# A change to a kernel

A Trainium2 kernel in raw Bass. Each change is traced through the code before it is run; then its result is given, and at the end why.

## The inputs

From the reference program:

~~~python
D_MODEL = 2048
BATCH = 1
SEQ = 256
DEPTH = 1
D_MIX = D_MODEL
D_SSD = D_MIX // 2
SSD_HEAD_DIM = 64
SSD_HEADS = D_SSD // SSD_HEAD_DIM
SSD_GROUPS = 2
SSD_HEADS_PER_GROUP = SSD_HEADS // SSD_GROUPS
SSD_STATE = 128
SSD_CONV = 5
SSD_CHUNK = 128
SSD_CONV_DIM = D_SSD + 2 * SSD_GROUPS * SSD_STATE
D_POOL = D_MIX - D_SSD
POOL_WINDOWS = (2, 4, 8, 16)
POOL_GROUPS = len(POOL_WINDOWS)
POOL_GROUP_DIM = D_POOL // POOL_GROUPS
D_IN_PROJ = D_SSD + SSD_CONV_DIM + 2 * SSD_HEADS + D_POOL
D_FF = 5632
FFN_CONV = 3
D_PLE = 256
EPS = 1e-6
F32 = jnp.float32
DEPTH_2 = 2
N_MIXERS = 2
N_FOX_LAYERS = (DEPTH_2 + 1) // 2
N_RET_LAYERS = DEPTH_2 // 2
FOX_HEAD_DIM = 128
FOX_HEADS = D_MODEL // FOX_HEAD_DIM
FOX_WIDTH = FOX_HEADS * FOX_HEAD_DIM
FOX_BLOCK = 128
FOX_IN_COLS = 4 * FOX_WIDTH + FOX_HEADS
RET_QK_DIM = 256
RET_HEADS = D_MODEL // RET_QK_DIM
RET_V_DIM = 2 * RET_QK_DIM
RET_QK_WIDTH = RET_HEADS * RET_QK_DIM
RET_V_WIDTH = RET_HEADS * RET_V_DIM
RET_CHUNK = 128
def setup_inputs(seed=0):
    out = dict(first_inputs(seed))
    for name, value in second_inputs(seed + 1).items():
        if name != "x":
            out[name + "_2"] = value
    return out
def setup_inputs(seed=0):
    import zlib
    import numpy as np
    out = dict(_drawn_inputs(seed))
    spreads = {}
    factors = {'mix_norm_pre': 2.675,
     'mix_norm_post': 3.727,
     'ssd_conv_b': 3.243,
     'ssd_norm': 5.015,
     'ffn_norm_pre': 3.505,
     'ffn_norm_post': 4.981,
     'ffn_conv_b': 5.13,
     'ple_norm_pre': 8.0,
     'ple_norm_post': 5.334,
     'fox_q_gain_2': 8.0,
     'fox_k_gain_2': 8.0,
     'ssd_d': 4.978}
    for name, (base, spread) in spreads.items():
        noise = np.random.default_rng([zlib.crc32(name.encode()), seed]).standard_normal(out[name].shape)
        drawn = base * np.exp(spread * noise) if base else spread * noise
        out[name] = __import__('jax').numpy.asarray(drawn.astype(out[name].dtype))
    for name, factor in factors.items():
        out[name] = (out[name] * factor).astype(out[name].dtype)
    return out
~~~

## The kernel

This version passes the check below. Parts that the changes do not touch are left out, as marked.

~~~python
from contextlib import ExitStack
import numpy as np
import concourse.bass as bass
from concourse import mybir
F32 = mybir.dt.float32
FR = mybir.dt.float32r
ALU = mybir.AluOpType
ACT = mybir.ActivationFunctionType
AX = mybir.AxisListType.X
T = 256
D = 2048
KT = D // 128
FF = 5632
FT = FF // 128
NRAW = 5
NHL = 5
AHEAD = 4
ALPHA = 4.0 ** 0.25
NEG = -1.0e30
PCOL = {}
_at = 0
for _name, _n in (("mix_pre", 16), ("mix_post", 16), ("ffn_pre", 16), ("ffn_post", 16), ("ple_pre", 16),
                  ("ple_post", 16), ("conv_w", 60), ("conv_b", 12), ("ssd_d", 8), ("ssd_norm", 8),
                  ("pool_scale", 8), ("fconv_w", 132), ("fconv_b", 44), ("q_gain", 1), ("k_gain", 1),
                  ("ln_g", 32), ("ln_b", 32), ("dt_bias", 32), ("a_log", 32), ("b_f", 16)):
    PCOL[_name] = _at
    _at += _n
# ... lines 28 to 34 stand in the diff
NCON = _at
def shape_constants():
    i = np.arange(128)
    up = (i[:, None] <= i[None, :]).astype(np.float32)
    lo = (i[:, None] >= i[None, :]).astype(np.float32)
# ... lines 40 to 52 stand in the diff
    t = np.arange(T)
    for g, k in enumerate((2, 4, 8, 16)):
        n = np.clip(t + k - k // 2, 0, T) - np.clip(t - k // 2, 0, T)
        cnt[g] = np.float32(1) / n.astype(np.float32)
    rcnt = np.broadcast_to(cnt.reshape(1, 4 * T), (128, 4 * T))
    lg = np.log1p(-np.exp2(-5.0 - np.arange(8, dtype=np.float64)))
    diff = (t[None, :] - t[:, None]).astype(np.float64)
    dec = np.where(diff[None] >= 0, np.exp(np.maximum(diff, 0)[None] * lg[:, None, None]), 0.0) / 16.0
    dec = np.concatenate([dec[:, 0:128, :], dec[:, 128:256, 128:256]], axis=2).astype(np.float32)
    return np.ascontiguousarray(con), np.ascontiguousarray(rcnt), np.ascontiguousarray(dec)
def weight_plan():
    plan = []
    def turned(name, col, ks, cols=256):
        return [(name, col, k0, n, cols) for k0, n in ks]
    full = [(k, 4) for k in range(0, 16, 4)]
    nat = [(k, 2) for k in range(0, 16, 2)]
    def two_first(name, ks, last):
        a, b = turned(name, 0, ks), turned(name, 256, ks)
        n = len(ks) - last
        out = a[:n] + b[:n] + a[n:] + b[n:]
        for c in range(512, D, 256):
            out += turned(name, c, ks)
        return out
    for c in (2048, 2304, 1024, 1280, 1536, 1792):
        plan += turned("w_in", c, full)
        if c == 1024:
            plan.append(("w_in", 2560, 0, 16, 32))
    for g in range(4):
        plan += turned("w_in", 2592 + 256 * g, full)
        if g > 1:
            plan.append((f"pool{g - 2}", 0, 0, 2, 256))
    for c in (0, 256, 512, 768):
        plan += turned("w_in", c, full)
        if c < 512:
            plan.append((f"pool{2 + c // 256}", 0, 0, 2, 256))
# ... lines 88 to 94 left out
    for c in range(0, D, 256):
        plan.append(("w_ple", c, 0, 2, 256))
    for c in range(0, D, 256):
        plan += turned("w_ple_gate", c, full)
    for g in range(4):
# ... lines 100 to 103 left out
        if g == 0:
            plan.append(("fox_w_in", 4 * D, 0, 16, 16))
# ... lines 106 to 123 left out
def block_kernel(nc, a, out):
# ... lines 125 to 129 left out
    with ExitStack() as ctx:
# ... lines 131 to 134 left out
        wlo = [sb(f"wlo{i}", [128, 1024], FR) for i in range(NHL)]
        hT = sb("hT", [128, KT, T])
        xa = sb("xa", [128, KT, 2 * T], FR)
        xb = sb("xb", [128, 24, 2 * T], FR)
        S1 = sb("S1", [128, 16, T])
        S2 = sb("S2", [128, 16, T])
        par = sb("par", [128, NPAR])
        con = sb("con", [128, NCON])
        X = sb("X", [128, 1632])
        rs = sb("rs", [128, T])
        rs2 = sb("rs2", [128, T])
        rsn = sb("rsn", [128, 2])
        acc = sb("acc", [128, T])
        sq = sb("sq", [128, 2, T])
        ev = sb("ev", [128, 6, T])
        sm = sb("sm", [128, 520])
        hot = sb("hot", [16, 16], FR)
        rows = sb("rows", [16, 2, 2 * T], FR)
        rowf = S2[0:16, 8:10, :]
        bank = [ctx.enter_context(nc.psum_tensor(f"bank{i}", [128, 512], F32)) for i in range(8)]
        def pc(name, j=0, n=1):
# ... lines 156 to 162 stand in the diff
        for i in range(NRAW):
            sems[f"raw{i}"] = ctx.enter_context(nc.semaphore(f"s_raw{i}"))
        queue = {n: [] for n in ("pe", "act", "dve", "pool", "sp")}
        count = dict.fromkeys(sems, 0)
        def put(engine, fn, waits, mark=True):
            if mark:
                count[engine] += 1
            queue[engine].append((waits, fn, engine if mark else None, 1))
            return (engine, count[engine])
        def dma(sem, dst, src, waits=()):
            count[sem] += 16
            queue["sp"].append((waits, lambda e: e.dma_start(dst, src), sem, 16))
            return (sem, count[sem])
        def pe(fn, *waits):
            return put("pe", fn, waits)
        def pe_(fn, *waits):
            return put("pe", fn, waits, False)
        def act(fn, *waits):
            return put("act", fn, waits)
        def dve(fn, *waits):
            return put("dve", fn, waits)
        def pool(fn, *waits):
            return put("pool", fn, waits)
        def mm(o, l, r, start, stop=False):
            return lambda e: e.matmul(o, l, r, start=start, stop=stop, skip_group_check=True)
        def tt(o, x, y, op):
            return lambda e: e.tensor_tensor(o, x, y, op)
        def stt(o, x, s, y, op0, op1):
            return lambda e: e.scalar_tensor_tensor(out=o, in0=x, scalar=s, in1=y, op0=op0, op1=op1)
        def ts(o, x, s1, s2, op0, op1=None):
            if op1 is None:
                return lambda e: e.tensor_scalar(o, x, s1, None, op0)
            return lambda e: e.tensor_scalar(o, x, s1, s2, op0, op1)
        def fn(o, x, f, **kw):
            return lambda e: e.activation(o, x, f, **kw)
# ... lines 198 to 202 left out
        def load_piece(i):
            name, col, k0, n, cols = plan[i]
            src = mats[name][k0 * 128:(k0 + n) * 128, col:col + cols].rearrange("(k p) c -> p k c", p=128)
            dst = raw[i % NRAW][:, 0:n * cols].rearrange("p (k c) -> p k c", c=cols)
            waits = split[i - NRAW] if i >= NRAW else ()
            landed[i] = dma(f"raw{i % NRAW}", dst, src, waits)
        def split_piece(i):
# ... lines 210 to 213 left out
            hi = act(fn(h, r, ACT.Copy), landed[i], *free)
            lo = dve(tt(l, r, f32(h), ALU.subtract), landed[i], hi, *free)
            split[i] = (hi, lo)
        state = {"load": 0, "split": 0, "use": 0, "late": 0}
        late = []
        def load_ahead(n=None):
            while state["load"] < min(state["split"] + NRAW if n is None else n, len(plan)):
                if state["load"] >= NRAW and split[state["load"] - NRAW] is None:
# ... lines 222 to 224 left out
        def ahead(n=None):
            for i in range(state["split"], min(state["use"] + AHEAD + 1 if n is None else n, len(plan))):
# ... lines 227 to 229 left out
        def later(n, f):
            state["late"] += 1
            late.append((state["use"] + n, state["late"], f))
# ... lines 233 to 246 left out
        def take(kind):
            base = 0 if kind == "w" else 4
            n = next(base + (turn[kind] + q) % 4 for q in range(4) if freed[base + (turn[kind] + q) % 4] is not None)
            turn[kind] = n - base + 1
            w = freed[n]
            freed[n] = None
            return n, w
        def give(n, *marks):
            freed[n] = marks
        open_banks = {}
        def use(operand, ready, done=None, first=True, last=True, one_half=False):
# ... lines 258 to 264 left out
            if first:
                open_banks[name, col] = [take("w") for _ in range(tiles)]
# ... lines 267 to 322 left out
        def turned(cols, done):
            def narrow_done(j, b, m):
# ... lines 325 to 328 left out
                def turn():
                    b, free = take("x")
                    for t in range(2):
                        m = pe(lambda e, t=t: e.transpose(bank[b][:, cols * t:cols * t + cols], y[:, 128 * t:128 * t + 128],
                                                          ident[0:cols, 0:cols]), m1, con_in, *free)
# ... lines 334 to 337 left out
        def split_tile(dst, x, *waits, scale=None):
            if scale is None:
                hi = act(fn(dst[:, 0:T], x, ACT.Copy), *waits)
                return dve(tt(dst[:, T:2 * T], x, f32(dst[:, 0:T]), ALU.subtract), hi, *waits)
            hi = act(fn(dst[:, 0:T], x, ACT.Copy, scale=scale), *waits)
            return dve(stt(dst[:, T:2 * T], x, scale, f32(dst[:, 0:T]), ALU.mult, ALU.subtract), hi, *waits)
        class Squares:
# ... lines 345 to 348 left out
            def add(self, x, *waits, last=False):
                s = Squares.n % 2
                Squares.n += 1
                m = act(fn(sq[:, s, :], x, ACT.Square), *waits, *Squares.sq_free[s])
                if last:
                    self.rest.append((s, m))
                    return m
                self.add_square(sq[:, s, :], m)
# ... lines 357 to 365 left out
        def root(dst, width, eps, mark, rest=()):
            b, free = take("x")
            m = pe(mm(bank[b][:, 0:T], ones, acc[:, :], True, not rest), mark, *free, con_in)
            last_acc[0] = (m,)
            for s, ready in rest:
                m = pe(mm(bank[b][:, 0:T], ones, sq[:, s, :], False, (s, ready) == rest[-1]), ready)
                Squares.sq_free[s] = (m,)
            return root_of(dst, b, m, width, eps)
        def root_of(dst, b, m, width, eps):
            m = act(fn(dst[:, :], bank[b][:, 0:T], ACT.Sqrt, scale=1.0 / width, bias=eps_ap(eps)), m, *rs_free[id(dst)], eps_in)
# ... lines 376 to 380 left out
        for q in range(4):
            x_in.append(dma(f"x{q}", hT[:, 4 * q:4 * q + 4, :], x_view[:, 4 * q:4 * q + 4, :]))
            load_ahead(q + 1)
        con_in = dma("con", con[:, :], a["con"])
        EPS = {1e-6: sm[:, 516:517], 1e-5: sm[:, 517:518], 128e-6: sm[:, 518:519]}
        def eps_ap(v):
            return EPS[v]
        dve(lambda e: e.memset(sm[:, 516:517], 1e-6))
        dve(lambda e: e.memset(sm[:, 518:519], 128e-6))
        eps_in = dve(lambda e: e.memset(sm[:, 517:518], 1e-5))
        xa_in = [None] * KT
        for j in range(KT):
            xa_in[j] = split_tile(xa[:, j, :], hT[:, j, :], x_in[j // 4], par_in, scale=pc("mix_pre", j))
            if j % 4 == 3:
                ahead(1 + j // 4)
        def squares_while(at, ready, factor):
            sqs = Squares(*last_acc[0])
            def two(j):
                def f():
                    for i in (j, j + 1):
                        at["sq"] = act(fn(S1[:, i, :], hT[:, i, :], ACT.Square), ready(i))
                        sqs.add_square(S1[:, i, :], at["sq"])
                return f
            later(1, lambda: steps(*[two(j) for j in range(0, KT, 2)], lambda: None, lambda: factor(sqs.mark)))
        hot_in = act(fn(hot[:, :], ident[0:16, 0:16], ACT.Copy), con_in)
        mix = {}
        def mix_factor(ready):
            b, free = take("x")
            for t in range(2):
                m = pe(mm(bank[b][:, t:t + 1], acc[:, 128 * t:128 * t + 128], ones[:, 0:1], True, True), ready, con_in, *free)
            m = act(fn(rsn[:, :], bank[b][:, 0:2], ACT.Sqrt, scale=1.0 / D, bias=eps_ap(1e-6)), m, eps_in)
            give(b, m)
            mix["rsn"] = dve(lambda e: e.reciprocal(rsn[:, :], rsn[:, :]), m)
            mix["rs"] = root(rs, D, 1e-6, ready)
        squares_while(mix, lambda j: x_in[j // 4], mix_factor)
        x_used = xa_in[KT - 1]
        hflat = hT[:, :, :].rearrange("p k t -> p (k t)")
        E = [hflat[:, 768 * i:768 * i + 768] for i in range(2)]
        W = [hflat[:, 1536 + 512 * i:1536 + 512 * i + 512] for i in range(2)]
        rcnt = hflat[:, 2560:3584]
        wt = [hflat[:, 3584 + 128 * i:3584 + 128 * i + 128] for i in range(4)]
        def load_counts():
            mix["rc"] = dma("rc", rcnt, a["rcnt"], (x_used, mix["sq"]))
        later(12, load_counts)
        cpad = [X[:, 272 * i:272 * i + 260] for i in range(2)] + [X[:, 550 + 272 * i:550 + 272 * i + 260] for i in range(2)]
# ... lines 426 to 432 stand in the diff
        def xready(k):
            return (xa_in[k],)
        def log1p_exp_neg_abs(z, w, t0, *waits):
            v = [sm[:, t0 + w * i:t0 + w * i + w] for i in range(5)]
            m = act(fn(v[0], z, ACT.Abs), *waits)
            m = act(fn(v[0], v[0], ACT.Exp, scale=-1.0), m)
            m1 = dve(ts(v[1], v[0], 1.0, None, ALU.add), m)
            m2 = act(fn(v[2], v[1], ACT.Ln), m1)
            m3 = dve(ts(v[3], v[1], 1.0, None, ALU.subtract), m1)
            m4 = dve(ts(v[4], v[3], 0.0, None, ALU.is_equal), m3)
            m5 = dve(tt(v[3], v[3], v[4], ALU.add), m4)
            m6 = dve(lambda e: e.reciprocal(v[3], v[3]), m5)
            m7 = dve(tt(v[2], v[2], v[3], ALU.mult), m6, m2)
            m8 = dve(tt(v[2], v[2], v[4], ALU.add), m7)
# ... lines 447 to 453 stand in the diff
            for t in range(2):
                m1 = dve(stt(dtv[:, 32 * t:32 * t + 32], bank[b][:, 32 * t:32 * t + 32], rsn[:, t:t + 1],
                             pc("dt_bias", 0, 32), ALU.mult, ALU.add), m, mix["rsn"], par_in)
            give(b, m1)
            r, m2 = log1p_exp_neg_abs(dtv, 64, 192, m1)
            m3 = dve(stt(dtv, dtv, 0.0, r, ALU.max, ALU.add), m2)
            ea = sm[:, 192:224]
            m4 = act(fn(ea, pc("a_log", 0, 32), ACT.Exp), m2, par_in)
            for t in range(2):
                m5 = dve(stt(da[:, 32 * t:32 * t + 32], dtv[:, 32 * t:32 * t + 32], -1.0, ea, ALU.mult, ALU.mult), m3, m4)
            ssd["dt"] = m5
            later(2, cums)
        def cums():
            up, lo = cc("tri_up"), cc("tri_lo")
            d0f, d0b, d1f, d1b = da[:, 0:16], da[:, 16:32], da[:, 32:48], da[:, 48:64]
            b, free = take("x")
            B = bank[b]
            pe_(mm(B[:, 0:16], up[:, 0:128], d0f, True), ssd["dt"], *free, con_in)
            pe_(mm(B[:, 16:32], lo[:, 128:256], d0b, False))
            pe_(mm(B[:, 16:32], ones, d1b, False))
# ... lines 474 to 482 stand in the diff
            pe_(mm(B[0:16, 128:256], d1f, up[:, 0:128], False))
            pe_(mm(B[0:16, 256:512], d1b, lo[:, 0:256], False))
            m = pe(mm(B[0:16, 256:384], d0b, lo[:, 128:256], False, True))
            m1 = act(fn(rowf[:, :, :].rearrange("p a t -> p (a t)"), B[0:16, :], ACT.Copy), m)
            give(b, m1)
            m2 = act(fn(rows[:, 0, :], rowf[:, :, :].rearrange("p a t -> p (a t)"), ACT.Copy), m1)
            ssd["rows"] = dve(tt(rows[:, 1, :], rowf[:, :, :].rearrange("p a t -> p (a t)"), f32(rows[:, 0, :]),
                                 ALU.subtract), m2)
        conv_in = [None] * 12
        cpad_free = [()] * 4
        def conv_done(c):
            raw_in, ys = [None, None], [None, None]
            lot = 2 if c == 10 else 0
            def done(j, b, m):
                p = cpad[lot + j]
                raw_in[j] = dve(halves(p[:, 2:258], bank[b]), m, *cpad_free[lot + j], pads_in)
                give(b, raw_in[j])
                if j == 1:
                    later({8: 7, 10: 4}.get(c, 1), lambda: steps(scaled, *parts, silu))
            def scaled():
                for j in range(2):
                    p = cpad[lot + j]
                    raw_in[j] = pool(tt(p[:, 2:258], p[:, 2:258], rs[:, :], ALU.mult), raw_in[j], mix["rs"])
            def taps(qs):
                if qs[0] == 0:
                    ys[:] = [ev_take() for j in range(2)]
                m = list(raw_in)
                for q in qs:
                    for j in range(2):
                        p, y, ch = cpad[lot + j], ys[j][1], c + j
                        if q == 0:
                            f = ts(y, p[:, 0:256], pc("conv_w", 5 * ch), pc("conv_b", ch), ALU.mult, ALU.add)
                            m[j] = dve(f, raw_in[j], *ys[j][2])
                        else:
                            f = stt(y, p[:, q:q + 256], pc("conv_w", 5 * ch + q), y, ALU.mult, ALU.add)
                            m[j] = dve(f, m[j])
                        cpad_free[lot + j] = (m[j],)
                raw_in[:] = m
            cuts = (0, 5) if c in (8, 10) else (0, 3, 5)
            parts = [lambda lo=lo, hi=hi: taps(range(lo, hi)) for lo, hi in zip(cuts, cuts[1:])]
            def silu():
                for j in range(2):
                    conv_in[c + j] = act(fn(S1[:, c + j, :], ys[j][1], ACT.Silu), raw_in[j])
# ... lines 526 to 538 stand in the diff
            for s in range(2):
                m = pe(lambda e, s=s: e.transpose(bank[b][:, 128 * s:128 * s + 128], S1[:, c, 128 * s:128 * s + 128], ident),
                       conv_in[c], con_in, *free)
            xnat_in[c] = act(fn(xnat[:, :, 128 * c:128 * c + 128], bank[b][:, 0:256].rearrange("p (s t) -> p s t", s=2),
                                ACT.Copy), m)
            give(b, xnat_in[c])
        E_free, W_free = [(), ()], [(), ()]
        wt_free = [()] * 4
        ybank = {}
        y_in = [None] * 8
        def head_decay(h):
            b, free = take("x")
            B = bank[b]
            hh = hot[:, h:h + 1].broadcast_to((16, 128))
            for d in range(2):
                pe_(mm(B[:, 256 * d:256 * d + 256], hh, rows[:, 0, 256 * d:256 * d + 256], d == 0), ssd["rows"], hot_in, *free)
                m = pe(mm(B[:, 256 * d:256 * d + 256], hh, rows[:, 1, 256 * d:256 * d + 256], False, d == 1))
            def args():
                head_args(h, b, m)
            later(1, args)
# ... lines 559 to 584 stand in the diff
            wt_free[2 * (h % 2)] = (p5,)
            w_in_[h] = p5
            later(2, lambda: head_out(h, p5))
        def head_out(h, ready):
            c = h // 2
            if h % 2 == 0:
                ybank[c] = take("x")
            b, free = ybank[c]
            w = W[h % 2]
            o = bank[b][64 * (h % 2):64 * (h % 2) + 64, 0:256]
            pe_(mm(o, xnat[:, 0, 64 * h:64 * h + 64], w[:, 0:256], True), ready, xnat_in[c], *free)
            m = pe(mm(o, xnat[:, 1, 64 * h:64 * h + 64], w[:, 256:512], False, True))
            W_free[h % 2] = (m,)
            if h % 2:
                y_in[c] = dve(stt(S1[:, c, :], S1[:, c, :], pc("ssd_d", c), bank[b][:, 0:256], ALU.mult, ALU.add), m, xnat_in[c])
                give(b, y_in[c])
        def heads(h):
            if h < 16:
                head_decay(h)
                later(2 + h % 2, lambda: heads(h + 1))
        for c, blk in ((8, 0), (10, 0), (0, 1), (2, 1), (4, 1), (6, 1)):
            block(4, xop, xready, conv_done(c))
# ... lines 607 to 614 stand in the diff
                if c == 0:
                    later(6, lambda: heads(0))
        mixed = [None, None]
        ub_free, up_free = [()], cpad_free[2:4]
        xb_in = [None] * 22
        def pool_done(g):
            win = (2, 4, 8, 16)[g]
            def done(j, b, m):
                p = upad[j]
                m1 = dve(halves(p[:, 8:264], bank[b]), m, pads_in, *up_free[j])
                give(b, m1)
                m2 = pool(tt(p[:, 8:264], p[:, 8:264], rs[:, :], ALU.mult), m1, mix["rs"])
                src, step, k = p, 1, 0
                width = 272
                while step < win:
                    dst = ubuf[k % 2]
                    width -= step
                    m2 = pool(tt(dst[:, 0:width], src[:, 0:width], src[:, step:step + width], ALU.add), m2, *ub_free[0])
                    src, step, k = dst, 2 * step, k + 1
                o = 8 - win // 2
                n, y, free = ev_take()
                m2 = pool(tt(y, src[:, o:o + 256], rcnt[:, 256 * g:256 * g + 256], ALU.mult), m2, mix["rc"], *free)
# ... lines 637 to 646 left out
        def pool_out(g):
            def done(j, b, m):
# ... lines 649 to 653 left out
                def part():
                    xb_in[kt] = split_tile(xb[:, kt, :], y, m1, par_in, scale=pc("pool_scale", 2 * g + j))
# ... lines 656 to 660 left out
        def z_done(c):
            def done(j, b, m):
# ... lines 663 to 665 left out
                m2 = pool(tt(y, y, rs[:, :], ALU.mult), m1, mix["rs"])
# ... lines 667 to 670 left out
                def gated():
                    if y_in[ch] is None:
# ... lines 673 to 675 left out
                    m4 = pool(tt(S1[:, ch, :], S1[:, ch, :], y, ALU.mult), m3, y_in[ch])
                    ev_free[n] = (m4,)
                    grp = ch // 4
                    if ch % 4 == 0:
                        ssd["sq"] = Squares(*last_acc[0])
                    ssd["sq"].add(S1[:, ch, :], m4)
                    if ch % 4 == 3:
                        later(1, lambda: normed(grp, ssd["sq"].mark))
                def normed(grp, mark):
                    k = root(rs2, 512, 1e-6, mark)
                    def part(qs):
                        def f():
                            k1 = [dve(stt(S1[:, q, :], S1[:, q, :], pc("ssd_norm", q), rs2[:, :], ALU.mult, ALU.mult), k)
                                  for q in qs]
                            rs_free[id(rs2)] = (k1[-1],)
                            for q, m in zip(qs, k1):
                                xb_in[q] = split_tile(xb[:, q, :], S1[:, q, :], m)
# ... lines 693 to 710 left out
        def sum_squares_done(j, b, m):
            sqs, waits = mixer["sqs"], mixer["end"]
            if j >= KT - 2:
                read = sqs.add(bank[b][:, 0:T], m, last=True)
                give(b, dve(lambda e: e.tensor_copy(S1[:, j, :], bank[b][:, 0:T]), read, *waits))
                return
            m1 = dve(halves(S1[:, j, :], bank[b]), m, *waits)
            give(b, m1)
            sqs.add(S1[:, j, :], m1)
# ... lines 720 to 729 left out
        def residual(sqs, post, pre, in_use, *waits, between=()):
# ... lines 731 to 735 left out
            def finish(j):
                if pre:
                    hi = act(fn(xa[:, j, 0:T], hT[:, j, :], ACT.Copy, scale=pc(pre, j)), hm[j], *in_use)
                    xa_in[j] = dve(stt(xa[:, j, T:2 * T], hT[:, j, :], pc(pre, j), f32(xa[:, j, 0:T]), ALU.mult,
                                       ALU.subtract), hi, *in_use)
                else:
                    hi = act(fn(xa[:, j, 0:T], hT[:, j, :], ACT.Copy), hm[j], *in_use)
                    xa_in[j] = dve(tt(xa[:, j, T:2 * T], hT[:, j, :], f32(xa[:, j, 0:T]), ALU.subtract), hi, *in_use)
            add = [dve, dve] + [pool] * (KT - 2)
            for j in range(KT):
                t[j] = dve(stt(S1[:, j, :], S1[:, j, :], pc(post, j), rs2[:, :], ALU.mult, ALU.mult), r1)
                hm[j] = add[j](tt(hT[:, j, :], hT[:, j, :], S1[:, j, :], ALU.add), t[j], *waits)
# ... lines 748 to 771 left out
        def gate_done(f):
            got = [None, None]
            def done(j, b, m):
                s = (f + j) % 4
                got[j] = dve(halves(gpad[s][:, 1:257], bank[b]), m, gp_in, *gp_free[s])
                give(b, got[j])
                if j == 1:
                    later(7 if f == 0 else 2, lambda: steps(scaled, taps, gelu))
            def scaled():
                for j in range(2):
                    p = gpad[(f + j) % 4]
                    got[j] = pool(tt(p[:, 1:257], p[:, 1:257], rs[:, :], ALU.mult), got[j], rs_at["rs"])
            def taps():
                for q in range(3):
                    for j in range(2):
# ... lines 787 to 789 left out
                        if q == 0:
                            got[j] = dve(ts(y, p[:, 0:256], pc("fconv_w", 3 * ch), pc("fconv_b", ch), ALU.mult, ALU.add),
                                         got[j], *gb_free[s])
                        else:
                            got[j] = dve(stt(y, p[:, q:q + 256], pc("fconv_w", 3 * ch + q), y, ALU.mult, ALU.add), got[j])
                        gp_free[s] = (got[j],)
            def gelu():
                for j in range(2):
                    y = gbuf[(f + j) % 4]
                    g_in[f + j] = act(fn(y, y, ACT.Gelu_apprx_tanh), got[j])
            return done
        def val_done(f, free):
            def done(j, b, m):
# ... lines 803 to 814 left out
                def high():
                    at["hi"] = act(fn(x[:, 0:T], v, ACT.Copy), at["m"], *free)
                def low():
                    xb_in[ch % 22] = dve(tt(x[:, T:2 * T], v, f32(x[:, 0:T]), ALU.subtract), at["hi"])
# ... lines 819 to 824 left out
        def ff_done(half, *waits):
            def done(j, b, m):
                sqs = ffd["sqs"]
                if half == 0:
                    give(b, dve(halves(S1[:, j, :], bank[b]), m, *waits))
                    return
                if j >= KT - 2:
                    m2 = dve(tt(S1[:, j, :], S1[:, j, :], bank[b][:, 0:T], ALU.add), m)
                    give(b, m2)
                    sqs.add(S1[:, j, :], m2, last=True)
# ... lines 835 to 838 left out
                m2 = pool(tt(S1[:, j, :], S1[:, j, :], y, ALU.add), m1)
                ev_free[n] = (m2,)
                sqs.add(S1[:, j, :], m2)
# ... lines 842 to 862 left out
        def ple_done(c):
            def done(j, b, m):
                pw_in[c + j] = act(fn(S2[:, c + j, :], bank[b][:, 0:T], ACT.Copy), m, *up_end)
# ... lines 866 to 874 left out
        def pgate_done(c):
            def done(j, b, m):
# ... lines 877 to 889 left out
                def gated():
                    m4 = dve(tt(S1[:, c + j, :], y, S2[:, c + j, :], ALU.mult), at["y"], pw_in[c + j], *s1_done)
                    ev_free[n] = (m4,)
                    at["m"] = m4
                def square():
                    ple_sqs.add(S1[:, c + j, :], at["m"], last=c + j >= KT - 2)
# ... lines 896 to 902 left out
        q_t = [S1[:, i, :] for i in range(4)]
        k_t = [S1[:, 4 + i, :] for i in range(4)]
        g_t = [S1[:, 8 + i, :] for i in range(4)]
        v_t = S1[:, 12:16, :].rearrange("p k t -> p (k t)").rearrange("p (s c) -> p s c", s=2)
        P = [X[:, 384 * i:384 * i + 384] for i in range(2)]
        PT = [X[:, 768 + 384 * i:768 + 384 * i + 384] for i in range(2)]
        cn = sm[:, 0:32]
        fz = sm[:, 32:64]
        fox = {}
        s1_end = (("pool", count["pool"]), ("dve", count["dve"]))
        def f_done(b, m):
# ... lines 914 to 917 left out
            m3 = dve(stt(fz, fz, 0.0, r, ALU.min, ALU.subtract), m2)
            def cum():
                up = cc("tri_up")
                b, free = take("x")
                B = bank[b]
                pe_(mm(B[:, 0:16], up[:, 0:128], fz[:, 0:16], True), m3, *free)
                pe_(mm(B[:, 16:32], ones, fz[:, 0:16], False))
                m = pe(mm(B[:, 16:32], up[:, 0:128], fz[:, 16:32], False, True))
                fox["c"] = dve(lambda e: e.tensor_copy(cn, B[:, 0:32]), m)
                give(b, fox["c"])
                b, free = take("x")
                B2 = bank[b]
                pe_(mm(B2[0:16, 0:256], fz[:, 0:16], up[:, 0:256], True), *free)
                m = pe(mm(B2[0:16, 128:256], fz[:, 16:32], up[:, 0:128], False, True))
                m1 = dve(ts(rowf[:, 0, :], B2[0:16, 0:256], -1.0, None, ALU.mult), m)
                give(b, m1)
                m2 = act(fn(rows[:, 0, 0:256], rowf[:, 0, :], ACT.Copy), m1)
# ... lines 935 to 941 left out
        def v_done(j, b, m):
            v_in[j] = act(fn(v_t[:, j, :], bank[b][:, :], ACT.Copy), m, *[x for f in v_free for x in f])
# ... lines 944 to 956 left out
        gains = sm[:, 519:520]
        gains_in = dve(tt(gains, pc("q_gain"), pc("k_gain"), ALU.mult))
        qf = [sm[:, 360 + 2 * i:362 + 2 * i] for i in range(4)]
        qf_in = [None] * 4
        def q_done(i):
            def done(j, b, m):
# ... lines 963 to 966 left out
                def square():
                    at["sq"] = act(fn(sq[:, j, :], d, ACT.Square), q_in[i + j], *Squares.sq_free[j])
                def total():
                    at["b"], free = take("x")
                    for t in range(2):
                        m = pe(mm(bank[at["b"]][:, t:t + 1], sq[:, j, 128 * t:128 * t + 128], ones[:, 0:1], True, True),
                               at["sq"], *free)
                    at["sum"] = m
                    Squares.sq_free[j] = (m,)
                def norm():
                    m4 = act(fn(qf[i + j], bank[at["b"]][:, 0:2], ACT.Sqrt, bias=eps_ap(128e-6)), at["sum"],
# ... lines 978 to 983 left out
        def k_done(i, after):
            def done(j, b, m):
# ... lines 986 to 990 left out
                def square():
                    at["sq"] = act(fn(sq[:, j, :], d, ACT.Square), m1, *Squares.sq_free[j])
                def total():
                    at["b"], free = take("x")
                    at["sum"] = pe(mm(bank[at["b"]][:, 0:T], ones, sq[:, j, :], True, True), at["sq"], *free)
                    Squares.sq_free[j] = (at["sum"],)
                def norm():
                    m4 = act(fn(r, bank[at["b"]][:, 0:T], ACT.Sqrt, scale=1.0 / 128, bias=eps_ap(1e-6)), at["sum"], *rr_free[j])
                    give(at["b"], m4)
                    m5 = dve(lambda e: e.reciprocal(r, r), m4)
                    k_in[i + j] = dve(stt(d, d, gains, r, ALU.mult, ALU.mult), m5, gains_in)
# ... lines 1002 to 1006 left out
        def attend(g, i, free_b):
            h = 4 * g + i
            w = h % 2
            def scores():
                b, free = take("x")
# ... lines 1012 to 1017 left out
                b2, free2 = take("x")
# ... lines 1019 to 1021 left out
                r0 = act(fn(PT[w][:, 0:256], B2[:, 0:256], ACT.Copy), m2, *PT_free[w])
# ... lines 1023 to 1025 left out
            def soft(b, m, r0, at):
                B = bank[b]
                p = P[w]
                mask = cc("mask_qk")
                stat = sm[:, 400 + 8 * w:408 + 8 * w]
                a0 = dve(stt(p[:, 0:128], B[:, 0:128], qf[i][:, 0:1], PT[w][:, 0:128], ALU.mult, ALU.add), m, r0, qf_in[i], *P_free[w])
                a1 = dve(stt(p[:, 128:384], B[:, 128:384], qf[i][:, 1:2], PT[w][:, 0:256], ALU.mult, ALU.add), m)
                qf_free[i] = (a1,)
                give(b, a1)
                a0 = dve(stt(p[:, 0:128], p[:, 0:128], cn[:, h:h + 1], mask[:, 128:256], ALU.add, ALU.add), a0, fox["c"])
                a1 = dve(stt(p[:, 128:384], p[:, 128:384], cn[:, 16 + h:17 + h], mask, ALU.add, ALU.add), a1)
# ... lines 1037 to 1039 left out
            def expo(a2, a3):
                p = P[w]
                stat = sm[:, 400 + 8 * w:408 + 8 * w]
                x0 = act(fn(p[:, 0:128], p[:, 0:128], ACT.Exp, bias=stat[:, 0:1], accum_out=stat[:, 2:3]), a2)
                x1 = act(fn(p[:, 128:384], p[:, 128:384], ACT.Exp, bias=stat[:, 1:2], accum_out=stat[:, 3:4]), a3)
                later(1, lambda: scaled(x0, x1))
            def scaled(x0, x1):
                p = P[w]
                stat = sm[:, 400 + 8 * w:408 + 8 * w]
                z = dve(lambda e: e.reciprocal(stat[:, 4:6], stat[:, 2:4]), x1)
                dve(ts(p[:, 0:128], p[:, 0:128], stat[:, 4:5], None, ALU.mult), z, x0)
                z = dve(ts(p[:, 128:384], p[:, 128:384], stat[:, 5:6], None, ALU.mult), z)
                st_free[w] = (z,)
                later(1, lambda: turn_p(z))
            def turn_p(ready):
                b, free = take("x")
                B = bank[b]
                for n in range(3):
                    m = pe(lambda e, n=n: e.transpose(B[:, 128 * n:128 * n + 128], P[w][:, 128 * n:128 * n + 128], ident),
                           ready, *free)
                P_free[w] = (m,)
                t = act(fn(PT[w][:, 0:384], B[:, 0:384], ACT.Copy), m)
                give(b, t)
                later(1, lambda: values(t))
            def values(ready):
                b, free = take("x")
# ... lines 1066 to 1095 left out
        def add_done(j, b, m):
# ... lines 1097 to 1102 left out
            y2[j] = dve(stt(S2[:, j, :], hT[:, j, :], ALPHA, y, ALU.mult, ALU.add), m1)
# ... lines 1104 to 1117 left out
        def shift():
            b, free = take("x")
            m = pe(mm(bank[b][:, 0:T], ones, acc[:, :], True, True), lnq["sum"], *free)
            lnq["shift"] = act(fn(rs[:, :], bank[b][:, 0:T], ACT.Copy, scale=1.0 / (128 * EARLY)), m, *rs_free[id(rs)])
            give(b, lnq["shift"])
            lnq["sq"] = Squares(m)
# ... lines 1124 to 1130 left out
            def last_two():
                for j in range(KT - 2, KT):
                    if lnq["layer"] == 0:
                        lnq[j] = dve(stt(S2[:, j, :], hT[:, j, :], ALPHA, rs[:, :], ALU.mult, ALU.subtract), lnq["shift"])
                    else:
                        lnq[j] = dve(tt(S2[:, j, :], S1[:, j, :], rs[:, :], ALU.subtract), lnq["shift"])
# ... lines 1137 to 1139 left out
        def squared(j):
            if j >= KT - 2:
                lnq["sq"].add(S2[:, j, :], lnq[j], last=True)
            else:
                m = act(fn(S1[:, j, :], S2[:, j, :], ACT.Square), lnq[j], *lnq["free"])
                lnq["sq"].add_square(S1[:, j, :], m)
# ... lines 1146 to 1158 left out
        def layer_norm(layer, finish):
            b, free = take("x")
            q, free2 = take("x")
            for j in range(EARLY, KT):
                if j == KT - 1:
                    k = pe(mm(bank[q][:, 0:T], ones, acc[:, :], True), lnq["sq"].mark, *free2)
                m = pe(mm(bank[b][:, 0:T], ones, S2[:, j, :], j == EARLY, j == KT - 1), lnq[j], *free)
            last_acc[0] = (k,)
            for s, ready in lnq["sq"].rest:
                k = pe(mm(bank[q][:, 0:T], ones, sq[:, s, :], False, s == lnq["sq"].rest[-1][0]), ready)
                Squares.sq_free[s] = (k,)
            mu = act(fn(rs[:, :], bank[b][:, 0:T], ACT.Copy, scale=1.0 / D), m, lnq[KT - 1])
            mu2 = act(fn(acc[:, :], rs[:, :], ACT.Square), mu, k)
            give(b, mu)
            var = dve(stt(rs2[:, :], bank[q][:, 0:T], 1.0 / D, acc[:, :], ALU.mult, ALU.subtract), mu2, *rs_free[id(rs2)])
            give(q, var)
            root = act(fn(rs2[:, :], rs2[:, :], ACT.Sqrt, bias=eps_ap(1e-5)), var)
            last_acc[0] = (var,)
            root = dve(lambda e: e.reciprocal(rs2[:, :], rs2[:, :]), root)
            cent = [pool(tt(S2[:, j, :], S2[:, j, :], rs[:, :], ALU.subtract), mu) for j in range(KT)]
            for j in range(KT + 1):
                if j < KT:
                    k1 = dve(stt(S2[:, j, :], S2[:, j, :], pc("ln_g", 16 * layer + j), rs2[:, :], ALU.mult, ALU.mult), root,
# ... lines 1182 to 1189 left out
        def to_operand(j, m):
            hi_in[j] = act(fn(xa[:, j, 0:T], S2[:, j, :], ACT.Identity, bias=pc("ln_b", j)), m, proj_end)
        def low(j):
            xa_in[j] = dve(stt(xa[:, j, T:2 * T], S2[:, j, :], pc("ln_b", j), f32(xa[:, j, 0:T]), ALU.add, ALU.subtract),
                           hi_in[j], proj_end)
        layer_norm(0, to_operand)
        hT_in = [pool(ts(hT[:, j, :], S2[:, j, :], pc("ln_b", j), None, ALU.add), hi_in[j], par_in) for j in range(KT)]
# ... lines 1197 to 1210 left out
        cos, sin = cc("cos"), cc("sin")
        pair = {}
        def rv_done(j, b, m):
            rv_in[j] = act(fn(rv[:, j, :], bank[b][:, :], ACT.Copy), m, *rv_free[0])
# ... lines 1215 to 1225 left out
        def rot_done(dst, got, after=None):
            def done(j, b, m):
# ... lines 1228 to 1233 left out
                (n1, t1, a1), (n2, t2, a2) = pair[0], pair[1]
                u1, u2 = ev[:, 4, :], ev[:, 5, :]
                x1 = pool(tt(u1, t2, sin, ALU.mult), a2, *rr_free[0])
                x2 = pool(tt(u2, t1, sin, ALU.mult), a1, *rr_free[1])
                def rest():
                    y1 = dve(tt(dst[0], t1, cos, ALU.mult), a1, *rqk_free[0])
                    y2_ = dve(tt(dst[1], t2, cos, ALU.mult), a2)
                    got[0] = dve(tt(dst[0], dst[0], u1, ALU.subtract), y1, x1)
                    got[1] = dve(tt(dst[1], dst[1], u2, ALU.add), y2_, x2)
                    rr_free[0], rr_free[1] = (got[0],), (got[1],)
# ... lines 1244 to 1249 left out
        def retain(h, free_b):
            w = h % 2
            def scores():
                b, free = take("x")
# ... lines 1254 to 1262 left out
            def values(ready):
                o_in = []
                for q in range(2):
                    b, free = take("x")
# ... lines 1267 to 1272 left out
                    k = act(fn(R[:, 12 + 2 * q:14 + 2 * q, :].rearrange("p k t -> p (k t)"), B[:, :], ACT.Copy), m, *ro_free[0])
# ... lines 1274 to 1283 left out
            def norm(k, o_in):
                b, free = take("x")
                m = pe(mm(bank[b][:, 0:T], ones, acc[:, :], True, True), k, *free)
                last_acc[0] = (m,)
                mu = act(fn(rs[:, :], bank[b][:, 0:T], ACT.Copy, scale=1.0 / 512), m, *rs_free[id(rs)])
                give(b, mu)
                later(1, lambda: centre(mu, o_in))
            def centre(mu, o_in):
                cent = [dve(tt(ro[j], ro[j], rs[:, :], ALU.subtract), mu, o_in[j]) for j in range(4)]
# ... lines 1293 to 1315 left out
        def ret_done(half, *waits):
            def done(j, b, m):
# ... lines 1318 to 1323 left out
                if half == 0:
                    ev_free[n] = (dve(stt(S1[:, j, :], hT[:, j, :], ALPHA, y, ALU.mult, ALU.add), m1, *waits),)
                    return
                y2[j] = dve(tt(S2[:, j, :], S1[:, j, :], y, ALU.add), m1, *lnq["heads"])
# ... lines 1328 to 1347 left out
        def store(j, m):
            m = act(fn(hT[:, j, :], S2[:, j, :], ACT.Identity, bias=pc("ln_b", 16 + j)), m)
# ... lines 1350 to 1383 left out
def kernel(**inputs):
# ... lines 1385 to 1395 left out
    packed = {
# ... lines 1397 to 1402 left out
        "ln_g": _np.hstack([col(x["ln_gain_2"][i]) for i in range(2)]),
        "ln_b": _np.hstack([col(x["ln_bias_2"][i]) for i in range(2)]),
# ... lines 1405 to 1407 left out
    arrays = {
        "xT": _np.ascontiguousarray(x["x"][0].T), "pT": _np.ascontiguousarray(x["p"][0, 0].T),
        "par": _np.ascontiguousarray(_np.hstack([packed[k] for k in PCOL])), "con": con, "rcnt": rcnt, "dec": dec,
# ... lines 1411 to 1421 left out
    out = nc.dram_tensor("out_0", (2048, 256), _mybir.dt.float32, kind="ExternalOutput").ap()
# ... lines 1423 to 1425 left out
~~~

## The check

Each version is built for the chip and then run in the instruction-level simulator with its race detector on. The run must end, and the outputs must be finite and agree with the reference within bounds. A version can fail by a data race, a semaphore race, a deadlock, NaN or inf, wrong values, a read of memory that it has not written, or a refusal by the build. The simulator fills memory that was never written with NaN and refuses most reads of bytes that still belong to an earlier tile. The race detector takes semaphore waits and drains, with what follows from them, as order. Queue order serves between TensorE's matmuls and transposes, except in the row-tile case below; on another engine it does not order a compute instruction's write after an earlier compute instruction's read, whatever the distance. It also counts as data races, when nothing orders them, two engines on one PSUM bank and 32-partition quadrant, reads included; two matmuls from different row tiles of one tiling mode into one bank and quadrant; and two Pool instructions in which different Q7 cores both read or both write the same 16 partitions, the cores being counted from each operand's start partition. A wait on an engine's compute instruction covers its earlier compute instructions. Most reads of SBUF or PSUM bytes last written under another tensor's name are refused, padding included.

## Change 1, to the kernel above

~~~diff
--- before.py
+++ after.py
@@ -28,7 +28,7 @@
 NPAR = _at
 CCOL = {}
 _at = 0
-for _name, _n in (("ident", 128), ("ones", 128), ("tri_up", 256), ("tri_lo", 256), ("mask_e", 768),
+for _name, _n in (("ident", 128), ("ones", 128), ("tri_up", 256), ("tri_lo", 256),
                   ("mask_qk", 256), ("cos", 256), ("sin", 256)):
     CCOL[_name] = _at
     _at += _n
@@ -40,13 +40,11 @@
     one = np.ones((128, 128), np.float32)
     zero = np.zeros((128, 128), np.float32)
     neg = np.float32(NEG)
-    mu = np.where(up > 0, np.float32(0), neg)
     ml = np.where(lo > 0, np.float32(0), neg)
     inv = (np.float32(10000.0) ** (-np.arange(0, 256, 2, dtype=np.float32) / np.float32(256))).astype(np.float32)
     ang = (inv[:, None] * np.arange(T, dtype=np.float32)[None, :]).astype(np.float32)
     parts = {"ident": np.eye(128, dtype=np.float32), "ones": one, "tri_up": np.hstack([up, one]),
-             "tri_lo": np.hstack([one, lo]), "mask_e": np.hstack([mu, zero, mu, ml, zero, ml]),
-             "mask_qk": np.hstack([zero, ml]), "cos": np.cos(ang).astype(np.float32),
+             "tri_lo": np.hstack([one, lo]), "mask_qk": np.hstack([zero, ml]), "cos": np.cos(ang).astype(np.float32),
              "sin": np.sin(ang).astype(np.float32)}
     con = np.hstack([parts[k] for k in CCOL]).astype(np.float32)
     cnt = np.zeros((4, T), np.float32)
@@ -156,7 +154,7 @@
             return par[:, PCOL[name] + j:PCOL[name] + j + n]
         def cc(name, lo=0, hi=None):
             return con[:, CCOL[name] + lo:CCOL[name] + (hi if hi is not None else dict(
-                ident=128, ones=128, tri_up=256, tri_lo=256, mask_e=768, mask_qk=256, cos=256, sin=256)[name])]
+                ident=128, ones=128, tri_up=256, tri_lo=256, mask_qk=256, cos=256, sin=256)[name])]
         ident, ones = cc("ident"), cc("ones")
         sems = {n: ctx.enter_context(nc.semaphore("s_" + n)) for n in ("pe", "act", "dve", "pool", "par", "con", "x", "x0", "x1", "x2", "x3", "dec0",
                                                                       "dec1", "rc", "p", "out")}
@@ -426,7 +424,7 @@
         upad = [X[:, 544 + 272 * i:544 + 272 * i + 272] for i in range(2)]
         ubuf = [X[:, 1088 + 272 * i:1088 + 272 * i + 272] for i in range(2)]
         xnat = S2[:, 0:8, :].rearrange("p k t -> p (k t)").rearrange("p (s c) -> p s c", s=2)
-        cb = S1[:, 12:16, :].rearrange("p (g s) t -> p g s t", g=2)
+        cbm = [S1[:, 12:15, :].rearrange("p k t -> p (k t)"), S1[:, 8:11, :].rearrange("p k t -> p (k t)")]
         pads_in = pool(lambda e: e.memset(X[:, 0:1632], 0.0))
         def xop(k):
             return xa[:, k, :]
@@ -447,7 +445,7 @@
             m9 = dve(tt(v[2], v[2], v[0], ALU.mult), m8)
             return v[2], m9
         dtv = sm[:, 0:64]
-        nA = sm[:, 64:128]
+        A = sm[:, 64:128]
         da = sm[:, 128:192]
         ssd = {}
         def dt_done(b, m):
@@ -474,9 +472,9 @@
             pe_(mm(B[:, 32:48], ones, d0f, False))
             pe_(mm(B[:, 32:48], up[:, 0:128], d1f, False))
             m = pe(mm(B[:, 48:64], lo[:, 128:256], d1b, False, True))
-            m = dve(ts(nA, B[:, 0:64], -1.0, None, ALU.mult), m)
+            m = dve(lambda e: e.tensor_copy(A, B[:, 0:64]), m)
             give(b, m)
-            ssd["nA"] = m
+            ssd["A"] = m
             b, free = take("x")
             B = bank[b]
             pe_(mm(B[0:16, 0:256], d0f, up[:, 0:256], True), *free)
@@ -526,13 +524,24 @@
                     ev_free[ys[j][0]] = (conv_in[c + j],)
             return done
         cb_in = [None, None]
-        def make_cb(g):
-            b, free = take("x")
-            for s in range(2):
-                m = pe(mm(bank[b][:, 256 * s:256 * s + 256], S1[:, 8 + g, 128 * s:128 * s + 128], S1[:, 10 + g, :], True, True),
-                       conv_in[8 + g], conv_in[10 + g], *free)
-            cb_in[g] = act(fn(cb[:, g, :, :].rearrange("p s t -> p (s t)"), bank[b][:, :], ACT.Copy), m)
-            give(b, cb_in[g])
+        def make_cb():
+            got = []
+            for g in range(2):
+                b, free = take("x")
+                for s in range(2):
+                    m = pe(mm(bank[b][:, 256 * s:256 * s + 256], S1[:, 8 + g, 128 * s:128 * s + 128], S1[:, 10 + g, :], True,
+                              True), conv_in[8 + g], conv_in[10 + g], *free)
+                got.append((b, m))
+            later(1, lambda: mask_cb(got))
+        def mask_cb(got):
+            up, lo = cc("tri_up")[:, 0:128], cc("tri_lo")[:, 128:256]
+            for g in range(2):
+                b, m = got[g]
+                for n, (src, mask) in enumerate(((0, up), (128, None), (384, up), (0, lo), (256, None), (384, lo))):
+                    o, c = cbm[g][:, 128 * n:128 * n + 128], bank[b][:, src:src + 128]
+                    f = (lambda e, o=o, c=c: e.tensor_copy(o, c)) if mask is None else tt(o, c, mask, ALU.mult)
+                    cb_in[g] = dve(f, got[1][1], con_in)
+                give(b, cb_in[g])
         xnat_in = [None] * 8
         def make_xnat(c):
             b, free = take("x")
@@ -559,26 +568,25 @@
         def head_args(h, b, m):
             B = bank[b]
             e_ = E[h % 2]
-            mask = cc("mask_e")
             for lo, hi, src, n in ((0, 256, 0, h), (256, 384, 128, 32 + h), (384, 512, 256, 16 + h), (512, 768, 256, 48 + h)):
-                k = dve(stt(e_[:, lo:hi], B[:, src:src + hi - lo], nA[:, n:n + 1], mask[:, lo:hi], ALU.add, ALU.add),
-                        m, ssd["nA"], x_used, mix["sq"], *E_free[h % 2])
+                k = act(fn(e_[:, lo:hi], B[:, src:src + hi - lo], ACT.Relu, scale=-1.0, bias=A[:, n:n + 1]),
+                        m, ssd["A"], x_used, mix["sq"], *E_free[h % 2])
             give(b, k)
             later(1, lambda: head_exp(h, k))
         def head_exp(h, k):
-            k = act(fn(E[h % 2], E[h % 2], ACT.Exp), k)
+            k = act(fn(E[h % 2], E[h % 2], ACT.Exp, scale=-1.0), k)
             later(1, lambda: head_w(h, k))
         w_in_ = [None] * 16
         def head_w(h, k):
             e_ = E[h % 2]
             g, w = h // 8, W[h % 2]
-            c0, c1 = cb[:, g, 0, :], cb[:, g, 1, :]
+            c = cbm[g]
             t0, t1 = wt[2 * (h % 2)], wt[2 * (h % 2) + 1]
             f = W_free[h % 2]
-            p0 = dve(stt(w[:, 0:256], e_[:, 0:256], dtv[:, h:h + 1], c0, ALU.mult, ALU.mult), k, cb_in[g], *f)
-            p1 = dve(stt(w[:, 256:512], e_[:, 512:768], dtv[:, 48 + h:49 + h], c1, ALU.mult, ALU.mult), k)
-            p2 = dve(stt(t0, e_[:, 384:512], dtv[:, 16 + h:17 + h], c0[:, 0:128], ALU.mult, ALU.mult), k, *wt_free[2 * (h % 2)])
-            p3 = dve(stt(t1, e_[:, 256:384], dtv[:, 32 + h:33 + h], c1[:, 128:256], ALU.mult, ALU.mult), k)
+            p0 = dve(stt(w[:, 0:256], e_[:, 0:256], dtv[:, h:h + 1], c[:, 0:256], ALU.mult, ALU.mult), k, cb_in[g], *f)
+            p1 = dve(stt(w[:, 256:512], e_[:, 512:768], dtv[:, 48 + h:49 + h], c[:, 512:768], ALU.mult, ALU.mult), k)
+            p2 = dve(stt(t0, e_[:, 384:512], dtv[:, 16 + h:17 + h], c[:, 384:512], ALU.mult, ALU.mult), k, *wt_free[2 * (h % 2)])
+            p3 = dve(stt(t1, e_[:, 256:384], dtv[:, 32 + h:33 + h], c[:, 256:384], ALU.mult, ALU.mult), k)
             E_free[h % 2] = (p3,)
             p4 = dve(tt(w[:, 0:128], w[:, 0:128], t0, ALU.add), p0, p2)
             p5 = dve(tt(w[:, 384:512], w[:, 384:512], t1, ALU.add), p1, p3)
@@ -607,8 +615,7 @@
             if c == 0:
                 use(xop, xready, turned(32, dt_done))
             if blk == 0 and c == 10:
-                later(7, lambda: make_cb(0))
-                later(7, lambda: make_cb(1))
+                later(7, make_cb)
             if blk:
                 for j in range(2):
                     later(5 + j, lambda c=c, j=j: make_xnat(c + j))
~~~

### Trace

1. Hunks in order.
   - `CCOL` loses `mask_e` (768 columns of `con`).
   - `shape_constants` loses `mu` and that part; `cc` loses the entry.
   - `cb` over S1 rows 12:16 becomes `cbm`: S1 rows 12:15 for group 0 and rows 8:11 for group 1.
   - `nA` becomes `A` in sm columns 64:128, an unsigned copy.
   - `make_cb(g)` becomes one `make_cb` holding two x banks, then `mask_cb` writing six 128-column blocks per group on DVE.
   - `head_args` moves from DVE to ACT with Relu. `head_exp` gains scale -1. `head_w` reads `cbm`.
   - Two `later(7)` calls become one.

2. Constants: does anything printed still need a removed name? `mask_qk` uses `zero` and `ml`, both kept. `parts[k] for k in CCOL` finds every key. `cc("tri_up")[:, 0:128]` is `up`, since the part is `hstack([up, one])`; `cc("tri_lo")[:, 128:256]` is `lo`, from `hstack([one, lo])`. `con` in SBUF is sized by `NCON`, which is computed from the same list. The line declaring the DRAM input is left out.

3. `cbm` shapes: S1 is [128, 16, 256], so three rows flatten to 768 contiguous columns, six blocks of 128. Group 0 ends with row 14; group 1 covers rows 8, 9 and 10.

4. Does the write to rows 8:11 destroy operands still being read? `make_cb` reads `S1[:, 8 + g, ...]` and `S1[:, 10 + g, :]`, rows 8, 10 for g=0 and 9, 11 for g=1. Every DVE operation in `mask_cb` waits `got[1][1]`, the last of the four matmuls, even for g=0. Matmuls complete in program order, as the Trainium skill's TensorE page states, so all four reads are over. Another printed reader, `make_xnat(c)`, uses c from 0 to 7 only.

5. Is the DVE overwrite ordered after the ACT Silu writes to rows 8 to 11? The g=1 matmul waits `conv_in[9]` and `conv_in[11]`, and g=0 waits 8 and 10. DVE waits the matmul, so the chain is ACT, PE, DVE. The early squares in `S1[:, i, :]`, rows 0 to 15, were consumed before `mix["rs"]`, since `root` waits the sum's mark. `scaled` waits `mix["rs"]` on Pool, then the taps, Silu and matmul follow. Rows 12:15 are therefore also free.

6. Block meaning. The bank has column 256*s + t.
   - n=0: src 0 times `up`, source block 0, t block 0, forward.
   - n=1: src 128, block 0, t block 1, unmasked.
   - n=2: src 384 times `up`, block 1, t block 1, forward.
   - n=3: src 0 times `lo`, block 0 backward.
   - n=4: src 256, block 1, t block 0.
   - n=5: src 384 times `lo`, block 1 backward.

   The old `mask_e` order was mu, zero, mu, ml, zero, ml: the same six places. `head_w` pairs e 0:256 with c 0:256, e 512:768 with c 512:768, e 384:512 with c 384:512, and e 256:384 with c 256:384. The pairs match.

7. Is the exponent the same? Before: exp(B - A + mask). Now Relu(-B + A) followed by Exp with scale -1 gives exp(min(B - A, 0)). `da` is dt times -1 times exp(a_log), so it is negative. Forward, a prefix sum at t ≥ s is at most the one at s; backward, `lo` gives suffix sums and t ≤ s has the larger magnitude. B - A is thus non-positive wherever the mask is 1, and the clamp removes only rounding. In masked places the factor is at most 1 and the product is with 0. Without the clamp those places could overflow and make inf times 0; the Relu closes that. The columns n = h, 32+h, 16+h and 48+h keep the order in which `cums` fills B[:, 0:64], all 64 of which are written.

8. Operands: ACT reads PSUM, writes fp32 SBUF, and takes bias `A[:, n:n + 1]` as [128,1]. That is the form the ScalarE page gives, func(scale*in + bias). `tt(o, c, mask, MUL)` has one PSUM input and one SBUF input, within the one-PSUM-input rule. `tensor_copy` from PSUM into fp32 SBUF is legal.

9. Engine move in `head_args`. For h=0: ACT waits `m`, `ssd["A"]` (DVE), `x_used` and `mix["sq"]`; all earlier hT readers in the E region are the ACT and DVE splits and the ACT squares, which these cover. `head_exp` waits k, the fourth Relu, which covers the earlier three. For h=2 the Relu waits `E_free[0]`, p3 of head 0. Is that mark set in time? Head 0 starts at time u, head 1 at u+2, head 2 at u+5; `head_w(0)` is issued at u+3 and `head_args(2)` at u+6. Middle trip h=8 and last h=15 follow the same period of five. `give(b, k)` now carries an ACT mark covering all four reads, so the next PE write to the bank waits for it.

10. `head_w`: p0 waits `cb_in[g]`, the group's sixth DVE block. p1 to p3 lack that wait but sit behind p0 on the same queue, whose wait is already met. Is `cb_in` set before head 0? If U is the use count after block c=10, `make_cb` falls at U+7, `mask_cb` at U+8, and `heads(0)` at U+4+6 or later, with `head_w(0)` three further on. The mark exists, including for g=1, first needed at h=8.

11. Two x banks are held from U+7 to U+8: can `take("x")` find none of four? The heads and `ybank` start after that. `cums` gives each bank before taking the next. Conv evacuation gives its bank at once in `done`. The inner lines of `use` and `turned` are left out, but the printed holders leave two banks.

12. Deadlock: each wait is on a mark already returned by `put` or `dma`, so no queue can wait for a later instruction. `mask_cb` on DVE waits matmuls whose `conv_in` depends on taps issued earlier.

13. Later overwrites: `sum_squares_done` rewrites S1 rows 8 to 14 on DVE, waiting the output-projection matmul `m`. That product needs `xb_in` from `normed`, hence `y_in`, hence the last `head_out`, which waits p5 of head 15. All `cbm` reads precede it. `A` in sm is not under the scratch of `log1p_exp_neg_abs(dtv, 64, 192, ...)`, which starts at column 192.

14. Weighing: no fault was met. The riskiest new access is the DVE write of `cbm[1]` over S1 rows 8:11, the matmul operands themselves; `cb_in[g] = dve(f, got[1][1], con_in)` closes it. What remains are the left-out lines around the x banks and other uses of S1. The forecast is a pass.

Verdict before the run: it passes the check (chance of passing: 88 in 100).

### Result

The version failed with a data race.

~~~text
PsumBankConflict: PSUM bank conflict (core 0): DVE READ(bank6) and the earlier PE WRITE(bank6) both use PSUM bank 6, partitions 0-31, and nothing orders them: the earlier instruction is PE instruction #291 and engine DVE is only synchronized with PE instructions through #287.
Prior Instruction I-2866 :  PE Matmult out=[dt.float32@bank6_set+256:[[512, 16], [1, 128]]] in=[dt.float32@con_set+640:[[1536, 128], [1, 128]], dt.float32@sm_set+144:[[520, 128], [1, 16]]] start_tensor_calc=False stop_tensor_calc=True tile_size=(128, 32) tile_position=(0, 0)  update:S[s_pe]++1
Current Instruction I-21628 : DVE TensorCopy wait:S[s_pe]>=29 out=[dt.float32@sm_set+64:[[520, 128], [1, 64]]] in=[dt.float32@bank6_set:[[512, 128], [1, 64]]]  update:S[s_dve]++1
~~~

## Trying a fix

No step of the trace found this. `put` stores the function and it runs only when the queues are emitted. In `cums`, `dve(lambda e: e.tensor_copy(A, B[:, 0:64]), m)` looks up `B` then, after `B = bank[b]` has rebound it to the second bank. The DVE TensorCopy therefore reads bank6, while its own wait, `s_pe` >= 29, covers PE only through #287, the first bank's last matmul. Four matmuls into the second bank follow; the fourth, `d0b` (sm+144) by `lo[:, 128:256]` (con+640), is #291. The removed `ts(nA, B[:, 0:64], ...)` took its slice at once. A repair must make the copy read the first bank; waiting for #291 would still copy wrong data. Other printed lambdas either bind their loop names or read names not rebound.

~~~diff
--- before.py
+++ after.py
@@ -473,5 +473,5 @@
             pe_(mm(B[:, 32:48], up[:, 0:128], d1f, False))
             m = pe(mm(B[:, 48:64], lo[:, 128:256], d1b, False, True))
-            m = dve(lambda e: e.tensor_copy(A, B[:, 0:64]), m)
+            m = dve(lambda e, B=B: e.tensor_copy(A, B[:, 0:64]), m)
             give(b, m)
             ssd["A"] = m
~~~

The default argument fixes `B` to the first bank, whose last matmul is exactly what `m` waits for, and `give(b, m)` then frees the bank that was really read. `A` receives the 64 sums that `head_args` expects. No wait, count or buffer changes. The remaining risk is a fault behind this one, in the masked products or the Relu exponents; the traced orders for S1 rows 8 to 14 and the E region hold, so a pass is likely. Chance of passing: 93 in 100.

The patched version passed the check.

The run confirms the late lookup of `B` and the work behind it in the simulator; the patched version was not run on a chip. The patch cures the fault: the copy reads the first bank under the wait it already had. It adds no order and gives up no part of the change. The bare lambda over `B` in `f_done` needs no mending as printed, because its second bank is `B2`.

## Why change 1 failed

The rule comes from `put`: it stores a callable that runs after the function has finished, so a free name holds its last binding, while an argument is fixed when the call is queued. The lines that emit the queues are left out, but the message bears out the late call: the copy's operand is `bank6`, the bank of the second group of matmuls.

A chip would be harmed: the PSUM page says a TensorE write and a VectorE read on one bank and quadrant at once raise an error. Even without collision, `A` would be wrong.

The trace in hindsight. Step 1 noted "an unsigned copy" and no later step asked when the `B` in the line that makes it is looked up. Step 7 said "The columns n = h, 32+h, 16+h and 48+h keep the order in which `cums` fills B[:, 0:64]", assuming that the copy reads that `B`. Step 11's remark that `cums` gives each bank before taking the next had the rebinding in view. Printed code sufficed: `queue[engine].append((waits, fn, ...))` stores the callable, `B = bank[b]` recurs below in `cums`, and the diff itself binds `lambda e, o=o, c=c:` in `mask_cb`.

Step 7's remark on masked places, "the factor is at most 1 and the product is with 0", holds for any finite `A`, since the Relu output is never negative; what needs the right `A` is its claim that the exponent is the same where the mask is 1. Step 9's count is right: head 2 comes at u+5 (2 then 3) and its `head_args` at u+6.

To carry over. When an edit hands a queue a lambda that is called later, check each free name in it for a rebinding between the queueing and the call, whether by a later line or by a later trip of a loop.
